# Stick-breaking attention: the transposed-weight copies are divided between the Scalar and Vector engines, and the Vector loop is reordered around its scans

A Trainium2 kernel in raw Bass, reviewed for correctness before it was run.

## The reference

~~~python
import math
import jax, jax.numpy as jnp
from jax import lax
import numpy as np
D_MODEL = 1024
BATCH = 1
SEQ = 2048
DEPTH = 1
DEC_BATCH = 1
DEC_SEQ = 32
PAST_LEN = 256
CHUNK = 64
N_META = 16
META_PAD = (-N_META) % CHUNK
HEAD_DIM = 64
A_HEADS = D_MODEL // 128
A_KV_HEADS = A_HEADS // 4
A_GROUP = A_HEADS // A_KV_HEADS
WINDOW = 128
WIN_CHUNKS = WINDOW // CHUNK
B_HEADS = D_MODEL // 256
SB_BLOCK = 128
C_HEADS = D_MODEL // 256
C_DK = HEAD_DIM
C_DV = HEAD_DIM
CONV_W = 4
GDN_CHUNK = 64
D_A = A_HEADS * HEAD_DIM
D_KV_A = A_KV_HEADS * HEAD_DIM
D_B = B_HEADS * HEAD_DIM
D_C = C_HEADS * C_DV
D_MIX = D_A + D_B + D_C
C_CONV = C_HEADS * (2 * C_DK + C_DV)
N_IN = D_A + 2 * D_KV_A + 3 * D_B + C_CONV + 2 * C_HEADS + D_MIX
RMS_EPS = 1e-6
NEG = -1e30
kernel_name = "hybrid_stream_swa_sb_gdn_step"
def rmsnorm(x, gain):
    xf = x.astype(jnp.float32)
    y = xf * lax.rsqrt(jnp.mean(xf * xf, axis=-1, keepdims=True) + RMS_EPS)
    return (y * gain.astype(jnp.float32)).astype(x.dtype)
def l2norm(x):
    return x * lax.rsqrt(jnp.sum(x * x, axis=-1, keepdims=True) + 1e-6)
def mixer_inputs(h, g_pre, w_in):
    b, t = h.shape[:2]
    u = jnp.einsum('btd,dn->btn', rmsnorm(h, g_pre), w_in)
    sizes = (D_A, D_KV_A, D_KV_A, D_B, D_B, D_B, C_CONV, C_HEADS, C_HEADS, D_MIX)
    cuts = [sum(sizes[:i + 1]) for i in range(len(sizes) - 1)]
    qa, ka, va, qb, kb, vb, xc, ac, bc, z = jnp.split(u, cuts, axis=-1)
    heads = lambda a, n: a.reshape(b, t, n, HEAD_DIM)
    return (heads(qa, A_HEADS), heads(ka, A_KV_HEADS), heads(va, A_KV_HEADS),
            heads(qb, B_HEADS), heads(kb, B_HEADS), heads(vb, B_HEADS), xc, ac, bc, z)
def mixer_output(h, o_a, o_b, o_c, z, g_post, w_out):
    o = jnp.concatenate([o_a, o_b, o_c], axis=-1) * jax.nn.silu(z)
    return h + rmsnorm(jnp.einsum('btm,md->btd', o, w_out), g_post)
def sink_attention(q, k, v, sinks, key_ok):
    s = jnp.einsum('bcqkgd,bcskd->bckgqs', q, k, preferred_element_type=jnp.float32) * (HEAD_DIM ** -0.5)
    s = jnp.where(key_ok[None, :, None, None, None, :], s, NEG)
    sink = jnp.broadcast_to(sinks.astype(jnp.float32).reshape(A_KV_HEADS, A_GROUP)[None, None, :, :, None, None],
                            s.shape[:-1] + (1,))
    p = jax.nn.softmax(jnp.concatenate([s, sink], axis=-1), axis=-1)[..., :-1]
    return jnp.einsum('bckgqs,bcskd->bcqkgd', p.astype(v.dtype), v)
def swa_prompt(q, k, v, sinks):
    b, t = q.shape[:2]
    n_c = (t + META_PAD) // CHUNK
    qc = jnp.pad(q, ((0, 0), (META_PAD, 0), (0, 0), (0, 0))).reshape(b, n_c, CHUNK, A_KV_HEADS, A_GROUP, HEAD_DIM)
    lead = META_PAD + WIN_CHUNKS * CHUNK
    to_chunks = lambda a: jnp.pad(a, ((0, 0), (lead, 0), (0, 0), (0, 0))).reshape(
        b, n_c + WIN_CHUNKS, CHUNK, A_KV_HEADS, HEAD_DIM)
    band = lambda a: jnp.concatenate([a[:, j:j + n_c] for j in range(WIN_CHUNKS + 1)], axis=2)
    k_band = band(to_chunks(k))
    v_band = band(to_chunks(v))
    ok = (jnp.arange((n_c + WIN_CHUNKS) * CHUNK) >= lead).reshape(n_c + WIN_CHUNKS, CHUNK)
    ok = jnp.concatenate([ok[j:j + n_c] for j in range(WIN_CHUNKS + 1)], axis=1)
    o = sink_attention(qc, k_band, v_band, sinks, ok)
    return o.reshape(b, n_c * CHUNK, D_A)[:, META_PAD:]
def swa_sample(q, k, v, cache_k, cache_v, sinks):
    b, t = q.shape[:2]
    n_keep = cache_k.shape[1]
    k_all = jnp.concatenate([cache_k, k], axis=1)
    v_all = jnp.concatenate([cache_v, v], axis=1)
    ok = jnp.ones((1, k_all.shape[1]), dtype=bool)
    o = sink_attention(q.reshape(b, 1, t, A_KV_HEADS, A_GROUP, HEAD_DIM), k_all[:, None], v_all[:, None], sinks, ok)
    return o.reshape(b, t, D_A), k_all[:, -n_keep:], v_all[:, -n_keep:]
def stick_breaking(q, k, v, q_pos, k_pos):
    z = jnp.einsum('bqhd,bkhd->bhqk', q, k, preferred_element_type=jnp.float32) * (HEAD_DIM ** -0.5)
    visible = k_pos[None, :] < q_pos[:, None]
    log_beta = jax.nn.log_sigmoid(z)
    log_keep = jnp.where(visible, jax.nn.log_sigmoid(-z), 0.0)
    later = lax.cumsum(log_keep, axis=3, reverse=True) - log_keep
    w = jnp.where(visible, jnp.exp(log_beta + later), 0.0)
    return jnp.einsum('bhqk,bkhd->bqhd', w.astype(v.dtype), v)
def sb_prompt(q, k, v):
    b, t = q.shape[:2]
    n_blk = -(-t // SB_BLOCK)
    pad = n_blk * SB_BLOCK - t
    pz = lambda a: jnp.pad(a, ((0, 0), (0, pad), (0, 0), (0, 0)))
    qp, kp, vp = pz(q), pz(k), pz(v)
    pos = jnp.arange(n_blk * SB_BLOCK)
    q_blocks = qp.reshape(b, n_blk, SB_BLOCK, B_HEADS, HEAD_DIM).transpose(1, 0, 2, 3, 4)
    o = lax.map(lambda a: stick_breaking(a[0], kp, vp, a[1], pos), (q_blocks, pos.reshape(n_blk, SB_BLOCK)))
    return o.transpose(1, 0, 2, 3, 4).reshape(b, n_blk * SB_BLOCK, D_B)[:, :t]
def sb_sample(q, k, v, cache_k, cache_v):
    b, t = q.shape[:2]
    past = cache_k.shape[1]
    k_all = jnp.concatenate([cache_k, k], axis=1)
    v_all = jnp.concatenate([cache_v, v], axis=1)
    o = stick_breaking(q, k_all, v_all, past + jnp.arange(t), jnp.arange(past + t))
    return o.reshape(b, t, D_B)
def depthwise_causal_conv(x_hist, w):
    return lax.conv_general_dilated(x_hist, w.astype(x_hist.dtype)[:, None, :], window_strides=(1,),
                                    padding='VALID', dimension_numbers=('NWC', 'WIO', 'NWC'),
                                    feature_group_count=w.shape[1])
def gated_delta_chunked(q, k, v, g, beta, s0, blk):
    b, t, h, _ = q.shape
    n = t // blk
    to_blocks = lambda a: a.reshape(b, n, blk, h, -1).transpose(1, 0, 3, 2, 4)
    q, k, v = to_blocks(q), to_blocks(k), to_blocks(v)
    g = to_blocks(g[..., None])[..., 0]
    beta = to_blocks(beta[..., None])[..., 0]
    gc = jnp.cumsum(g, axis=-1)
    incl = jnp.tril(jnp.ones((blk, blk), dtype=bool))
    strict = jnp.tril(jnp.ones((blk, blk), dtype=bool), -1)
    decay = jnp.exp(jnp.where(incl, gc[..., :, None] - gc[..., None, :], NEG))
    kb = k * beta[..., None]
    a_mat = jnp.where(strict, jnp.einsum('nbhid,nbhjd->nbhij', kb, k) * decay, 0.0)
    rhs = jnp.concatenate([v * beta[..., None], kb * jnp.exp(gc)[..., None]], axis=-1)
    sol = lax.linalg.triangular_solve(a_mat + jnp.eye(blk, dtype=jnp.float32), rhs, left_side=True,
                                      lower=True, unit_diagonal=True)
    u, w = sol[..., :C_DV], sol[..., C_DV:]
    qk = jnp.einsum('nbhid,nbhjd->nbhij', q, k) * decay
    q_dec = q * jnp.exp(gc)[..., None]
    k_dec = k * jnp.exp(gc[..., -1:] - gc)[..., None]
    g_last = jnp.exp(gc[..., -1])
    def step(s, xs):
        u_i, w_i, qk_i, qd_i, kd_i, gl_i = xs
        v_new = u_i - jnp.einsum('bhik,bhkv->bhiv', w_i, s)
        o_i = jnp.einsum('bhik,bhkv->bhiv', qd_i, s) + jnp.einsum('bhij,bhjv->bhiv', qk_i, v_new)
        s = s * gl_i[..., None, None] + jnp.einsum('bhik,bhiv->bhkv', kd_i, v_new)
        return s, o_i
    s, o = lax.scan(step, s0, (u, w, qk, q_dec, k_dec, g_last))
    return o.transpose(1, 0, 3, 2, 4).reshape(b, t, h, C_DV), s
def gdn_mixer(x_raw, a_raw, b_raw, conv_hist, s0, conv_w, a_log, dt_bias, o_norm):
    b, t = x_raw.shape[:2]
    hist = jnp.concatenate([conv_hist.astype(x_raw.dtype), x_raw], axis=1)
    new_hist = hist[:, -(CONV_W - 1):]
    y = jax.nn.silu(depthwise_causal_conv(hist, conv_w)).astype(jnp.float32)
    q, k, v = jnp.split(y, [C_HEADS * C_DK, 2 * C_HEADS * C_DK], axis=-1)
    q = l2norm(q.reshape(b, t, C_HEADS, C_DK)) * (C_DK ** -0.5)
    k = l2norm(k.reshape(b, t, C_HEADS, C_DK))
    v = v.reshape(b, t, C_HEADS, C_DV)
    g = -jnp.exp(a_log.astype(jnp.float32)) * jax.nn.softplus(a_raw.astype(jnp.float32) + dt_bias.astype(jnp.float32))
    beta = jax.nn.sigmoid(b_raw.astype(jnp.float32))
    blk = min(GDN_CHUNK, t)
    pad = (-t) % blk
    padt = lambda a: jnp.pad(a, ((0, 0), (0, pad)) + ((0, 0),) * (a.ndim - 2))
    o, s = gated_delta_chunked(padt(q), padt(k), padt(v), padt(g), padt(beta), s0.astype(jnp.float32), blk)
    o = rmsnorm(o[:, :t], o_norm)
    return o.reshape(b, t, D_C).astype(x_raw.dtype), new_hist, s
def setup_inputs(seed: int = 0) -> dict:
    key = jax.random.key(seed)
    ks = jax.random.split(key, 20)
    f32 = jnp.float32
    win_rows = min(WINDOW, PAST_LEN)
    nrm = lambda k, shape, scale: scale * jax.random.normal(k, shape, f32)
    dt = jnp.exp(jax.random.uniform(ks[15], (DEPTH, C_HEADS), f32, math.log(1e-3), math.log(1e-1)))
    return {
        'x_prompt': nrm(ks[0], (BATCH, SEQ, D_MODEL), 1.0),
        'x_sample': nrm(ks[1], (DEC_BATCH, DEC_SEQ, D_MODEL), 1.0),
        'cache_a_k': nrm(ks[2], (DEPTH, DEC_BATCH, win_rows, A_KV_HEADS, HEAD_DIM), 1.0),
        'cache_a_v': nrm(ks[3], (DEPTH, DEC_BATCH, win_rows, A_KV_HEADS, HEAD_DIM), 1.0),
        'cache_b_k': nrm(ks[4], (DEPTH, DEC_BATCH, PAST_LEN, B_HEADS, HEAD_DIM), 1.0),
        'cache_b_v': nrm(ks[5], (DEPTH, DEC_BATCH, PAST_LEN, B_HEADS, HEAD_DIM), 1.0),
        'state_c_conv': nrm(ks[6], (DEPTH, DEC_BATCH, CONV_W - 1, C_CONV), 1.0),
        'state_c_ssm': nrm(ks[7], (DEPTH, DEC_BATCH, C_HEADS, C_DK, C_DV), 0.1),
        'meta_tokens': nrm(ks[8], (N_META, D_MODEL), 1.0),
        'norm_pre': 1.0 + nrm(ks[9], (DEPTH, D_MODEL), 0.02),
        'norm_post': 1.0 + nrm(ks[10], (DEPTH, D_MODEL), 0.02),
        'w_in': nrm(ks[11], (DEPTH, D_MODEL, N_IN), D_MODEL ** -0.5),
        'w_out': nrm(ks[12], (DEPTH, D_MIX, D_MODEL), D_MIX ** -0.5),
        'sinks_a': nrm(ks[13], (DEPTH, A_HEADS), 0.5),
        'conv_c': nrm(ks[14], (DEPTH, CONV_W, C_CONV), CONV_W ** -0.5),
        'a_log_c': jnp.log(jax.random.uniform(ks[16], (DEPTH, C_HEADS), f32, 1.0, 16.0)),
        'dt_bias_c': dt + jnp.log(-jnp.expm1(-dt)),
        'onorm_c': 1.0 + nrm(ks[17], (DEPTH, C_DV), 0.02),
    }
def reference(x_prompt, x_sample, cache_a_k, cache_a_v, cache_b_k, cache_b_v, state_c_conv, state_c_ssm,
              meta_tokens, norm_pre, norm_post, w_in, w_out, sinks_a, conv_c, a_log_c, dt_bias_c, onorm_c):
    bp = x_prompt.shape[0]
    win_rows = cache_a_k.shape[2]
    hp = jnp.concatenate([jnp.broadcast_to(meta_tokens.astype(x_prompt.dtype)[None], (bp, N_META, D_MODEL)),
                          x_prompt], axis=1)
    hs = x_sample
    p_ak, p_av, p_bk, p_bv, p_cc, p_cs = [], [], [], [], [], []
    s_ak, s_av, s_bk, s_bv, s_cc, s_cs = [], [], [], [], [], []
    for l in range(DEPTH):
        qa, ka, va, qb, kb, vb, xc, ac, bc, z = mixer_inputs(hp, norm_pre[l], w_in[l])
        o_a = swa_prompt(qa, ka, va, sinks_a[l])
        o_b = sb_prompt(qb, kb, vb)
        o_c, conv_new, ssm_new = gdn_mixer(xc, ac, bc, jnp.zeros((bp, CONV_W - 1, C_CONV), xc.dtype),
                                           jnp.zeros((bp, C_HEADS, C_DK, C_DV), jnp.float32),
                                           conv_c[l], a_log_c[l], dt_bias_c[l], onorm_c[l])
        hp = mixer_output(hp, o_a, o_b, o_c, z, norm_post[l], w_out[l])
        p_ak.append(ka[:, -win_rows:])
        p_av.append(va[:, -win_rows:])
        p_bk.append(kb)
        p_bv.append(vb)
        p_cc.append(conv_new)
        p_cs.append(ssm_new)
        qa, ka, va, qb, kb, vb, xc, ac, bc, z = mixer_inputs(hs, norm_pre[l], w_in[l])
        o_a, ak_new, av_new = swa_sample(qa, ka, va, cache_a_k[l], cache_a_v[l], sinks_a[l])
        o_b = sb_sample(qb, kb, vb, cache_b_k[l], cache_b_v[l])
        o_c, conv_new, ssm_new = gdn_mixer(xc, ac, bc, state_c_conv[l], state_c_ssm[l],
                                           conv_c[l], a_log_c[l], dt_bias_c[l], onorm_c[l])
        hs = mixer_output(hs, o_a, o_b, o_c, z, norm_post[l], w_out[l])
        s_ak.append(ak_new)
        s_av.append(av_new)
        s_bk.append(kb)
        s_bv.append(vb)
        s_cc.append(conv_new)
        s_cs.append(ssm_new)
    y_prompt = hp[:, N_META:]
    y_sample = hs
    p_a_k, p_a_v = jnp.stack(p_ak), jnp.stack(p_av)
    p_b_k, p_b_v = jnp.stack(p_bk), jnp.stack(p_bv)
    p_c_conv, p_c_ssm = jnp.stack(p_cc), jnp.stack(p_cs)
    s_a_k, s_a_v = jnp.stack(s_ak), jnp.stack(s_av)
    s_b_k, s_b_v = jnp.stack(s_bk), jnp.stack(s_bv)
    s_c_conv, s_c_ssm = jnp.stack(s_cc), jnp.stack(s_cs)
    return (y_prompt, y_sample, p_a_k, p_a_v, p_b_k, p_b_v, p_c_conv, p_c_ssm,
            s_a_k, s_a_v, s_b_k, s_b_v, s_c_conv, s_c_ssm)
_drawn_inputs = setup_inputs
def setup_inputs(seed=0):
    import zlib
    import numpy as np
    out = dict(_drawn_inputs(seed))
    spreads = {}
    factors = {}
    for name, (base, spread) in spreads.items():
        noise = np.random.default_rng([zlib.crc32(name.encode()), seed]).standard_normal(out[name].shape)
        drawn = base * np.exp(spread * noise) if base else spread * noise
        out[name] = __import__('jax').numpy.asarray(drawn.astype(out[name].dtype))
    for name, factor in factors.items():
        out[name] = (out[name] * factor).astype(out[name].dtype)
    return out
~~~

## The kernel before

This version passed the check below.

Parts that the change does not touch are left out, as marked.

~~~python
from contextlib import ExitStack
import numpy as np
import concourse.bass as bass
from concourse import mybir
F32 = mybir.dt.float32
F32R = mybir.dt.float32r
BF16 = mybir.dt.bfloat16
ALU = mybir.AluOpType
ACT = mybir.ActivationFunctionType
AX = mybir.AxisListType
P = 128
D = 1024
KT = D // P
SEQ, NMETA, NSAMP, PAST, WIN = 2048, 16, 32, 256, 128
CH = 64
HD = 64
PAD = CH - NMETA
ROW0 = CH
SROW = ROW0 + SEQ
TILES = -(-(SROW + NSAMP) // P)
T = TILES * P
LAST = TILES - 1
SP0 = SROW - LAST * P
AH, AKV, BH, CHD = 8, 2, 4, 4
AG = AH // AKV
QA, KA, VA, QB, KB, VB, XC = 0, 512, 640, 768, 1024, 1280, 1536
AB, ZZ = 2304, 2312
VAW, VBW, ABW = 128, 256, 8
RV = VAW + VBW + ABW
SCALE = HD ** -0.5
NEG = -1e30
LN_EXP = "natural_log_exp_and_others"
BLOCKS = [(512 * b, min(512, T - 512 * b)) for b in range(-(-T // 512))]
NBLK = len(BLOCKS)
SWAPPED = 3
BT = 3
CW = BT * P
CBLOCKS = [(CW * b, min(CW, T - CW * b)) for b in range(-(-T // CW))]
NB = len(CBLOCKS)
SBLOCKS = [(max(PAD, CW * b), min(CW * (b + 1), SROW + NSAMP) - max(PAD, CW * b)) for b in range(NB)]
RAWZ = KT
LEVELS = 6
C_ID, C_TRI, C_BLK, C_LO, C_HI = 0, 128, 256, 384, 512
C_CTRI, C_CID, C_LVL = 640, 640 + CH, 640 + 2 * CH
C_EPS = C_LVL + LEVELS * CH
C_ONE = C_EPS + 1
NCF = C_EPS + 2
M_ID, M_DT, M_A0, M_A1, M_A, M_B = 0, 128, 192, 320, 576, 832
NCB = M_B + 128
# ... lines 50 to 76 left out
def stream_layer(nc, io):
    top = ExitStack()
    with top:
# ... lines 80 to 84 left out
        def sb(name, shape, dt=F32, st=top):
            return st.enter_context(nc.sbuf_tensor(fresh(name), shape, dt))
        def pb(name, shape, st):
            return st.enter_context(nc.psum_tensor(fresh(name), shape, F32))
        def sem(name, st):
            return nc.alloc_semaphore(name=fresh(name))
# ... lines 91 to 110 left out
        def rows_and_conv(cx, acc, side, begun):
            NC = 6
            UNITS = NC * NB
            QK = 4
            W4 = 4 * TILES
            CHUNKS = 2 + NC
            BESIDE = {UNITS: (0, 1), UNITS + 1: (2, 3), UNITS + 2: (4,), UNITS + 3: (5,), UNITS + 4: (6,), UNITS + 5: (7,)}
            KEEPS = {UNITS + 2: (1, 2, 3), UNITS + 3: (4,), UNITS + 4: (5, 6), UNITS + 5: (7,)}
            STORES = {UNITS + 1: (0,), UNITS + 2: (1, 2), UNITS + 3: (3,), UNITS + 4: (4,), UNITS + 5: (5,), UNITS + 6: (6, 7)}
            assert begun == 8
            with ExitStack() as st:
# ... lines 122 to 161 left out
                xp = io["x_prompt"][0]
                flat = lambda ap: ap.rearrange("p t h -> p (t h)")
                staging = (flat(y_odd[:, :, :]), flat(sg))
                gate_x, gate_t, gate_u, gate_g = (ga[:, n] for n in range(4))
# ... lines 166 to 184 left out
                with nc.Block() as block:
                    @block.sync
                    def _(sp):
# ... lines 188 to 247 left out
                        for par in range(2):
                            sp.dma_start(cx["S"][par * CH:par * CH + CH, 1],
                                         io["state_c_ssm"][0, 0].rearrange("(a b) k v -> b k a v", b=2)[par]).then_inc(s0_in, 16)
                        rows = lambda name: io[name][0, 0].rearrange("t h d -> t (h d)")
                        b0 = slice(VAW, VAW + VBW)
                        stores = [(rows("p_b_v")[0:NMETA, :], vrow[PAD:CH, 0, b0]),
# ... lines 254 to 262 left out
                        for q in range(UNITS + NC + 1):
                            n = tile_at(q)
                            if n is not None and n + 2 < TILES:
                                load_x(n + 2)
                            if q % 2 and tile_at(q - 1) is not None:
                                store_split(tile_at(q - 1))
                            b, i = divmod(q, NC)
# ... lines 270 to 332 left out
                    def _(act):
# ... lines 334 to 341 left out
                        def split_high(n):
                            b, (s, part) = n // BT, in_block(n)
                            act.wait_ge(kept, 2 * n + 2)
                            if b >= 2:
                                act.wait_ge(acc_ready, NC * (b - 1))
                                act.wait_ge(split_out[n % (2 * BT)], 32 * (n // (2 * BT)))
                            act.activation(h_hi[:, s, :, part], hf, ACT.Copy).then_inc(high, 1)
                        def weights_high(j):
                            act.wait_ge(w_raw_in[j % 2], 48 * (j // 2 + 1))
                            hi, _ = split_weights(j)
                            act.activation(hi, raw_weights(j), ACT.Copy).then_inc(w_high, 1)
                        def keep_raw(u):
                            b, c, w = unit(u)
# ... lines 355 to 361 left out
                            if u > UNITS - NC + 1:
                                act.wait_ge(conv_done, u - 1 - (UNITS - NC))
                            act.activation(raw[:, u % 2, 0:3], halo[:, c, :], ACT.Copy).then_inc(raw_kept, 1)
                            act.wait_ge(acc_ready, u + 1)
                            act.activation(raw[:, u % 2, 3:3 + w], acc[:, u % 2, 0:w], ACT.Copy).then_inc(raw_kept, 1)
                            if b == 1:
                                act.wait_ge(w_low, CHUNKS)
                            if b >= 2:
                                act.wait_ge(cv_out[c], 16 * (b - 1))
                            if u == 0:
                                act.wait_ge(vectors_kept, 2)
                            act.activation(y[b % 2][:, c, 0:w], acc[:, u % 2, 0:w], ACT.Copy, scale=taps[:, c, 3:4]).then_inc(tapped, 1)
                        def sigmoid(u):
                            b, c, w = unit(u)
# ... lines 376 to 423 left out
                        for q in range(UNITS + NC):
# ... lines 425 to 433 left out
                            n = tile_at(q)
                            if n is not None:
                                split_high(n)
                                if n + 1 < TILES:
# ... lines 438 to 449 left out
                    def _(dve):
# ... lines 451 to 546 left out
                        for q in range(UNITS + NC):
# ... lines 548 to 551 left out
                            n = tile_at(q)
                            if n is not None:
                                keep(n)
                            if 1 <= q <= UNITS:
                                taps_of(q - 1)
                            if UNITS - NC < q <= UNITS:
                                side.split_low(dve, q - 1 - (UNITS - NC))
                            if n is not None:
                                split_low(n)
                                if n + 1 < TILES:
# ... lines 562 to 576 left out
                    def _(pe):
# ... lines 578 to 627 left out
                        for q in range(UNITS + NC):
                            n = tile_at(q)
                            if n is not None:
                                turn(n)
                            if q < UNITS:
                                conv(q)
                            if q % 2 and tile_at(q - 1) is not None:
                                row(tile_at(q - 1))
                            for n in BESIDE.get(q, ()):
# ... lines 637 to 652 left out
        class SideProjection:
            def __init__(self, st, acc, tiles, sizes):
# ... lines 655 to 663 left out
                for size in sizes:
                    here = [at_hand[1 - recent], at_hand[recent]] if first == 0 else [at_hand[recent], at_hand[1 - recent]]
                    for b in here + [b for b in range(NB) if b not in here]:
                        step = len(self.step_end)
                        if b in at_hand.values():
# ... lines 669 to 712 left out
            def split_high(self, act, t):
                act.wait_ge(self.w_in_slot[t % 2], 32 * (t // 2 + 1))
                act.activation(self.w[:, self.slot[t], 0], self.raw[:, t % 2], ACT.Copy).then_inc(self.w_high, 1)
            def split_low(self, dve, t):
                dve.wait_ge(self.w_high, t + 1)
                w = self.w[:, self.slot[t]]
                dve.tensor_tensor(w[:, 1], self.raw[:, t % 2], w[:, 0].bitcast(F32), ALU.subtract).then_inc(self.w_low, 1)
            def keep(self, act, n):
                width = SBLOCKS[self.order[n][1]][1]
                act.wait_ge(self.acc_ready, n + 1)
                if n >= 2:
                    act.wait_ge(self.stored[n % 2], 16 * (n // 2))
                act.activation(self.stage[:, n % 2, 0:width], self.acc[:, n % 2, 0:width], ACT.Copy).then_inc(self.staged, 1)
                if n in self.splits_after:
                    self.split_high(act, self.splits_after[n])
# ... lines 728 to 759 left out
        def delta_net(cx, side, begun):
            with ExitStack() as st:
# ... lines 762 to 792 left out
                (tg_ready, dec_ready, dec_done, rows_ready, v_kept, rows_kept, kq_ready, at_ready, qk_ready, level,
                 xt0_ready, x_turned, xh_kept, y_ready, y_kept, z_ready, x_new, xt_ready, ks_ready, r_ready, vn_ready, vn_kept,
                 ds_ready, state_ready, o_ready, o_sum, o_squared, o_rss, o_ln, o_rstd, o_scaled, o_normed, ot_ready, ot_kept,
                 onorm_in, out_done, o_part, tile_in, o_stored) = (sem(n, st) for n in names)
                lvl = lambda l: cf[:, C_LVL + l * CH:C_LVL + (l + 1) * CH]
                by_bank = lambda ap: ap.rearrange("p (a b) i -> p b a i", b=2)
                part = lambda b: slice(b * CH, (b + 1) * CH)
                cols = lambda m: slice(m * P, (m + 1) * P)
                NL = LEVELS - 1
                S = cx["S"]
                POINTS = [8, 6] + [4, 1] * 5 + [4]
                PER = sum(POINTS)
                FIRST = [[KT * begun + m * PER + sum(POINTS[:p]) for p in range(len(POINTS))] for m in range(TILES + 1)]
# ... lines 806 to 812 left out
                with nc.Block() as block:
# ... lines 814 to 860 left out
                    def _(pe):
# ... lines 862 to 963 left out
                        for m in range(TILES + 1):
# ... lines 965 to 988 left out
                            beside(m, 1)
                            invert(1, [lambda: new_values(c)], [lambda: update_state(c)])
                            invert(2, [lambda: read_state(c + 1), lambda: outputs(c)], [lambda: new_values(c + 1)])
                            invert(3, [lambda: update_state(c + 1)], [lambda: outputs(c + 1)])
                            invert(4)
                            invert(5)
# ... lines 995 to 998 left out
                    def _(act):
                        def keep_turned(m, l):
                            keep_beside(m, (2 * l,))
                            act.wait_ge(x_turned, NL * m + l)
                            act.activation(xh[:, :, :, :].rearrange("p a c i -> p (a c i)"), b_xh.rearrange("p a i -> p (a i)"), ACT.Copy).then_inc(xh_kept, 1)
                            keep_beside(m, (2 * l + 1,))
                        def keep_beside(m, points):
# ... lines 1006 to 1017 left out
                        for m in range(TILES + 1):
                            if m < TILES:
# ... lines 1020 to 1026 left out
                                if m >= 2:
                                    act.wait_ge(r_ready, 8 * (m - 1))
                                act.activation(vr[:, m % 2], b_dr[:, 2:4, :].rearrange("p a (b v) -> p (a b) v", b=2), ACT.Copy).then_inc(v_kept, 1)
                                if m + 1 < TILES:
                                    load_tile(m + 1)
# ... lines 1032 to 1044 left out
                            if m:
                                act.wait_ge(ot_ready, m)
                                if m >= 2:
                                    act.wait_ge(o_stored, 16 * (m - 1))
                                act.activation(o_stage, b_ot.rearrange("p (a t) -> p a t", a=2), ACT.Copy).then_inc(ot_kept, 1)
                                act.wait_ge(ot_kept, m)
                                act.dma_start(mix[6:8, :, cols(m - 1)].rearrange("k p t -> p k t"), o_stage).then_inc(o_stored, 16)
                        act.wait_ge(o_stored, 16 * TILES)
                    @block.vector
                    def _(dve):
                        flat = lambda ap: ap.rearrange("p h i -> p (h i)")
                        def products(m):
                            dve.wait_ge(kq_ready, m + 1)
# ... lines 1058 to 1188 left out
        def window_attention():
            with ExitStack() as st:
# ... lines 1191 to 1211 left out
                PIECES = [0, 1, 4, 8, 12, TILES]
# ... lines 1213 to 1216 left out
                N = len(units)
# ... lines 1218 to 1229 left out
                with nc.Block() as block:
# ... lines 1231 to 1258 left out
                    def _(pe):
                        def scores(n):
                            m, s = units[n]
                            R, K = rows_of(m), keys(m)
# ... lines 1263 to 1283 left out
                        def turn(n):
                            m, s = units[n]
                            R = rows_of(m)
# ... lines 1287 to 1295 left out
                        def values(n):
                            m, s = units[n]
                            R = rows_of(m)
# ... lines 1299 to 1325 left out
                    def _(act):
                        def exps(n):
                            m, s = units[n]
                            R, K = rows_of(m), keys(m)
# ... lines 1330 to 1337 left out
                        def keep(n):
                            m, s = units[n]
                            R = rows_of(m)
                            act.wait_ge(pt_ready, n + 1)
                            if n >= 2:
                                act.wait_ge(o_ready, n - 1)
                            act.activation(pt[:, n % 2, 0, :, 0:R], b_pt[:, 0, :, 0:R], ACT.Copy).then_inc(pt_kept_act, 1)
                        for n in range(N + 2):
                            if n >= 2:
# ... lines 1347 to 1350 left out
                    def _(pool):
# ... lines 1352 to 1360 left out
                        for n, (m, s) in enumerate(units):
                            if s == 0 and m >= 1:
                                value_differences(m - 1)
                            R, K = rows_of(m), keys(m)
# ... lines 1365 to 1369 left out
                    def _(dve):
                        dve.wait_ge(sink_in, 16)
                        for s in range(2):
                            pairs = lambda ap: ap.rearrange("p (j g) -> p j g", j=AKV)
                            of = pairs(sink[:, :])[:, :, 2 * s:2 * s + 2]
                            dve.tensor_scalar(pairs(nsink[:, s, :]), of, -1.0, None, ALU.mult).then_inc(nsink_ready, 1)
                            dve.tensor_copy(pairs(psink[:, s, :]), of).then_inc(nsink_ready, 1)
                        dve.wait_ge(nsink_ready, 4)
                        def bias(n):
                            m, s = units[n]
                            R, K = rows_of(m), keys(m)
# ... lines 1381 to 1389 left out
                        def norm(n):
                            m, s = units[n]
                            R, K = rows_of(m), keys(m)
# ... lines 1393 to 1399 left out
                        def keep(n):
                            m, s = units[n]
                            R = rows_of(m)
# ... lines 1403 to 1428 left out
        def stick_breaking():
            KC = 512
            TAIL = 12
            QS, KS = 0, 4
            with ExitStack() as st:
# ... lines 1434 to 1454 left out
                for m in range(TILES + 1):
                    for a in range(2):
# ... lines 1457 to 1459 left out
                        L = (m + 1) * P
                        for k0 in range((L - 1) // KC * KC, -1, -KC):
                            steps.append((m, a, k0, min(KC, L - k0), k0 + KC >= L, k0 == 0))
                N = len(steps)
# ... lines 1464 to 1467 left out
                HALF_ROW = (T + 1) // 2
# ... lines 1469 to 1472 left out
                def columns(s):
                    return row_base(s) + steps[s][2], row_base(s) + steps[s][2] + steps[s][3] + 1
                prod_free = []
                for s in range(N):
                    lo, hi = columns(s)
                    prod_free.append(max([e + 1 for e in range(s) if rowno[e] != rowno[s] and columns(e)[0] < hi and lo < columns(e)[1]], default=0))
                GROUPS = -(-TILES // 2)
                krow_turned, krow_kept, krow_out = sem("krow_turned", st), sem("krow_kept", st), [sem(f"krow_out{i}", st) for i in range(2)]
# ... lines 1481 to 1495 left out
                def keep_weights(eng, s, hh, copy):
# ... lines 1497 to 1499 left out
                    R = rows_of(steps[s][0])
# ... lines 1501 to 1508 left out
                with nc.Block() as block:
# ... lines 1510 to 1537 left out
                    def _(pe):
                        def scores(s):
                            m, a, k0, nk, first, last_ = steps[s]
                            R = rows_of(m)
# ... lines 1542 to 1556 left out
                            else:
                                for hh in range(2):
                                    half = slice(hh * CH, hh * CH + CH)
                                    last = pe.matmul(b_z[0:R, s % 2, hh, 0:nk], reg[half, QS + a, q0:q0 + R], reg[half, KS + a, k0:k0 + nk],
                                                     start=True, stop=not masks, skip_group_check=True)
                            for hh in range(2):
                                for n, (at, mask) in enumerate(masks):
                                    w = min(P, nk - at)
                                    last = pe.matmul(b_z[0:R, s % 2, hh, at:at + w], identb[0:R, 0:R], cb[0:R, mask:mask + w], start=False,
                                                     stop=(n == len(masks) - 1), skip_group_check=True)
                            last.then_inc(z_ready, 1)
                        def turn(s):
                            R, c0 = rows_of(steps[s][0]), row_base(s) + steps[s][2]
                            for hh in range(2):
                                pe.wait_ge(prod_ready, 2 * s + hh + 1)
                                if s >= 1:
                                    pe.wait_ge(wt_kept[hh], s)
                                for t, (_, part, at) in enumerate(key_tiles(s, hh)):
                                    kn = part.stop - part.start
                                    last = pe.transpose(b_w[0:kn, hh, t, 0:R], prod[0:R, hh, c0 + at:c0 + at + kn], ident[0:R, 0:R])
                                last.then_inc(wt_ready, 1)
                        def values(s):
                            m, a, k0, nk, first, last_ = steps[s]
                            R = rows_of(m)
                            pe.wait_ge(wt_kept0, s + 1)
                            pe.wait_ge(wt_kept1, s + 1)
                            if first and rowno[s] >= 1:
                                pe.wait_ge(o_kept, rowno[s])
                            if m == TILES:
                                pe.wait_ge(vc_done, 1)
                            heads = [key_tiles(s, hh) for hh in range(2)]
                            for t in range(len(heads[0])):
                                for hh in range(2):
                                    v, part, at = heads[hh][t]
                                    last = pe.matmul(b_o[hh * CH:hh * CH + CH, 0:R], v, wt[part, s % 2, hh, t, 0:R],
                                                     start=(first and t == 0), stop=(last_ and t == len(heads[0]) - 1))
                            last.then_inc(o_ready, 1)
                        def turn_keys(g):
                            if g:
                                pe.wait_ge(krow_kept, g)
                            else:
                                pe.wait_ge(vend_kept, 1)
                            for m in key_group(g):
                                for a in range(2):
                                    at = (m % 2) * VBW + a * P
                                    last = pe.transpose(b_k[:, at:at + P], reg[:, KS + a, m * P:(m + 1) * P], ident)
                            last.then_inc(krow_turned, 1)
                        for s in range(N + 3):
                            if s < N:
                                scores(s)
                            if s == 0:
                                for a in range(2):
                                    last = pe.transpose(b_k[:, a * (TILES + 1):(a + 1) * (TILES + 1)], vends[0:TILES + 1, a * P:(a + 1) * P],
                                                        ident[0:TILES + 1, 0:TILES + 1])
                                last.then_inc(vend_ready, 1)
                                pe.wait_ge(cache_in, 64)
                                for a in range(2):
                                    for t in range(2):
                                        last = pe.transpose(b_w[:, 0, 2 * a + t, :], kc[:, t, a * P:(a + 1) * P], ident)
                                last.then_inc(turned, 1)
                            if s == 2:
                                pe.wait_ge(kct_kept, 1)
                            if 2 <= s < N + 2:
                                turn(s - 2)
                            if s < N:
                                if 0 <= s - (N - TAIL) < GROUPS:
                                    turn_keys(s - (N - TAIL))
                            if s >= 3:
                                values(s - 3)
                    @block.scalar
                    def _(act):
                        def sigmoids(s):
                            m, a, k0, nk, first, last_ = steps[s]
                            R = rows_of(m)
                            act.wait_ge(z_ready, s + 1)
                            if s >= 2:
                                act.wait_ge(prod_ready, 2 * (s - 1))
                            act.activation(keepb[0:R, s % 2, :, 0:nk], b_z[0:R, s % 2, :, 0:nk], ACT.Sigmoid, scale=-SCALE).then_inc(keep_ready, 1)
                        def keep_keys(g):
                            act.wait_ge(krow_turned, g + 1)
                            if g >= 2:
                                act.wait_ge(krow_out[g % 2], krow_transfers(g % 2, g))
                            width = VBW * len(key_group(g))
                            act.activation(krow[:, g % 2, 0:width], b_k[:, 0:width], ACT.Copy).then_inc(krow_kept, 1)
                        for s in range(N + 2):
                            if s < N:
                                sigmoids(s)
                            if s >= 2:
                                for hh in range(2):
                                    keep_weights(act, s - 2, hh, lambda o, i: act.activation(o, i, ACT.Copy))
                            if s < N:
                                if 0 <= s - (N - TAIL) < GROUPS:
                                    keep_keys(s - (N - TAIL))
                    @block.gpsimd
                    def _(pool):
                        def store_outputs(b, tiles_done):
                            c0, w = BLOCKS[b]
                            pool.wait_ge(o_kept, 2 * tiles_done)
                            pool.dma_start(mix[4:6, :, c0:c0 + w].rearrange("k p t -> p k t"), reg[:, QS:QS + 2, c0:c0 + w]).then_inc(o_stored, 16)
                        pool.memset(vcprev[0:1, 0, :], 0.0).then_inc(first_zero, 1)
                        for b in range(NBLK - 1):
                            store_outputs(b, 4 * (b + 1))
                        store_outputs(NBLK - 1, TILES + 1)
                        pool.wait_ge(o_stored, 16 * NBLK)
                    @block.vector
                    def _(dve):
                        def open_row(s):
                            m, a, k0, nk, first, last_ = steps[s]
                            R, c0 = rows_of(m), row_base(s) + k0
                            if prod_free[s]:
                                dve.wait_ge(wt_ready, 2 * prod_free[s])
                            if first:
                                dve.memset(prod[0:R, :, c0 + nk:c0 + nk + 1], 1.0).then_inc(one_ready, 1)
                                dve.wait_ge(one_ready, rowno[s] + 1)
                            else:
                                dve.wait_ge(prod_ready, 2 * s)
                            dve.wait_ge(keep_ready, s + 1)
                        def scan(s, hh):
                            m, a, k0, nk, first, last_ = steps[s]
                            R, c0 = rows_of(m), row_base(s) + k0
                            kv = keepb[0:R, s % 2, hh, 0:nk][:, ::-1]
                            dve.tensor_tensor_scan(prod[0:R, hh, c0:c0 + nk][:, ::-1], kv, kv, prod[0:R, hh, c0 + nk:c0 + nk + 1],
                                                   ALU.mult, ALU.bypass).then_inc(prod_ready, 1)
                        def keep_out(row):
                            m, a = row // 2, row % 2
                            q0, cnt = (SROW, NSAMP) if m == TILES else (m * P, SP0 if m == LAST else P)
                            dve.tensor_scalar(reg[:, QS + a, q0:q0 + cnt], b_o[:, 0:cnt], vend[:, a, m:m + 1], None, ALU.add).then_inc(o_kept, 1)
                        for s in range(N + 4):
                            if s == 1:
                                dve.wait_ge(turned, 1)
                                dve.tensor_copy(kcT[:, :, :], b_w[:, 0, :, :].rearrange("p (a t) k -> p a (t k)", a=2)).then_inc(kct_kept, 1)
                                dve.wait_ge(vend_ready, 1)
                                dve.tensor_copy(vend[:, :, :], b_k[:, 0:2 * (TILES + 1)].rearrange("p (a m) -> p a m", a=2)).then_inc(vend_kept, 1)
                                dve.wait_ge(cache_in, 64)
                                dve.wait_ge(first_zero, 1)
                                dve.tensor_tensor(vc[:, :, :], vcprev[:, :, :], vc[:, :, :], ALU.subtract).then_inc(vc_done, 1)
                                dve.wait_ge(vend_kept, 1)
                            if s >= 4 and steps[s - 4][5]:
                                dve.wait_ge(o_ready, s - 3)
                                keep_out(rowno[s - 4])
                            if s < N:
                                open_row(s)
                                for hh in range(2):
                                    scan(s, hh)
        def output():
            with ExitStack() as st:
                whi, wlo = (sb(n, [P, KT, D], F32R, st=st) for n in ("whi", "wlo"))
                mhi, mlo = (sb(n, [P, 3, KT, P], F32R, st=st) for n in ("mhi", "mlo"))
                zsig = sb("zsig", [P, 3, RAWZ, P], st=st)
                gpost = sb("gpost", [P, D], st=st)
                xres = sb("xres", [P, 3, D], st=st)
                ssq, lnv, rstd = (sb(n, [P, 3], st=st) for n in ("ssq", "lnv", "rstd"))
                yy = sb("yy", [P, 3, D], st=st)
                b_y = pb("b_y", [P, 3, D], st)
                mix_in, x_in, y_out = ([sem(f"{n}{i}", st) for i in range(3)] for n in ("mix_in", "x_in", "y_out"))
                names = "gpost_in w_hi w_lo z_sig z_gated gated m_hi m_lo y_ready sq_done ln_done rstd_done normed summed".split()
                (gpost_in, w_hi, w_lo, z_sig, z_gated, gated, m_hi, m_lo, y_ready, sq_done, ln_done, rstd_done, normed,
                 summed) = (sem(n, st) for n in names)
                xp, yp = io["x_prompt"][0], io["y_prompt"][0]
                LOOPS = (TILES - 8) // 3
                SPLIT0 = 5
                mixed, gates = (sb(n, [P, 3, KT, P], st=st) for n in ("mixed", "gates"))
                mtile = lambda s: mixed[:, s]
                ztile = lambda s, k: gates[:, s, 0:k, :]
                exact = lambda n: isinstance(n, int)
                def rows(ap, n, base):
                    return ap[bass.ds(n * P + base, P), :]
                def steps(eng, step):
                    def written_out(n):
                        step(lambda d: (n + d, (n + d) % 3, (n + d) // 3), lambda d: n + d < TILES)
                    for n in range(3):
                        written_out(n)
                    with eng.Fori(0, LOOPS) as i:
                        for u in range(3):
                            step(lambda d: (3 * i + (u + 3 + d), (u + d) % 3, i + (1 + (u + d) // 3)), lambda d: True)
                    for n in range(3 * LOOPS + 3, TILES):
                        written_out(n)
                def reuse(eng, semaphore, n):
                    if not exact(n) or n >= 3:
                        eng.wait_ge(semaphore, n - 2)
                with nc.Block() as block:
                    @block.sync
                    def _(sp):
                        def load(n, s, q):
                            c = slice(n * P, (n + 1) * P) if exact(n) else bass.ds(n * P, P)
                            reuse(sp, m_lo, n)
                            sp.dma_start(mtile(s), mix[:, :, c].rearrange("k p t -> p k t")).then_inc(mix_in[s], 16)
                            sp.dma_start(ztile(s, KT), sz[:, :, c].rearrange("k p t -> p k t")).then_inc(mix_in[s], 16)
                            reuse(sp, summed, n)
                            if exact(n) and n == 0:
                                sp.dma_start(xres[CH:P, s, :], xp[0:CH, :]).then_inc(x_in[s], 32)
                            elif exact(n) and n == LAST:
                                sp.dma_start(xres[0:SP0, s, :], xp[SEQ - SP0:SEQ, :]).then_inc(x_in[s], 16)
                                sp.dma_start(xres[SP0:SP0 + NSAMP, s, :], io["x_sample"][0]).then_inc(x_in[s], 16)
                            else:
                                sp.dma_start(xres[:, s, :], rows(xp, n, -CH)).then_inc(x_in[s], 32)
                        def step(ahead, has):
                            n, s, q = ahead(0)
                            if exact(n) and n == 1:
                                sp.dma_start(gpost[:, :], io["norm_post"].to_broadcast([P, D])).then_inc(gpost_in, 16)
                            load(n, s, q)
                        steps(sp, step)
                    @block.tensor
                    def _(pe):
                        def step(ahead, has):
                            n, s, q = ahead(0)
                            pe.wait_ge(m_lo, n + 1)
                            reuse(pe, normed, n)
                            for c in range(2):
                                cols = slice(c * 512, (c + 1) * 512)
                                for k in range(KT):
                                    if exact(n) and n == 0 and c == 0:
                                        pe.wait_ge(w_lo, k + 1)
                                    for p, (m_, w_) in enumerate(((mhi, whi), (mhi, wlo), (mlo, whi))):
                                        last = pe.matmul(b_y[:, s, cols], m_[:, s, k, :], w_[:, k, cols],
                                                         start=(k == 0 and p == 0), stop=(k == KT - 1 and p == 2))
                            last.then_inc(y_ready, 1)
                        steps(pe, step)
                    @block.scalar
                    def _(act):
                        def z_sigmoid(n, s, q):
                            act.wait_ge(mix_in[s], 32 * q + 32)
                            reuse(act, z_gated, n)
                            act.activation(zsig[:, s], ztile(s, RAWZ), ACT.Sigmoid).then_inc(z_sig, 1)
                        def high(n, s, q):
                            act.wait_ge(gated, n + 1)
                            reuse(act, y_ready, n)
                            act.activation(mhi[:, s], mtile(s), ACT.Copy).then_inc(m_hi, 1)
                        def inverse_rms(n, s, q):
                            act.wait_ge(y_ready, n + 1)
                            if not exact(n) or n >= 3:
                                act.wait_ge(y_out[s], 32 * q)
                            act.activation(yy[:, s], b_y[:, s, :], ACT.Square, accum_out=ssq[:, s:s + 1]).then_inc(sq_done, 1)
# ... lines 1790 to 1799 left out
                        for k in range(KT):
                            act.activation(whi[:, k, :], w_raw[:, k, :], ACT.Copy).then_inc(w_hi, 1)
                            if k == SPLIT0 - 1:
                                z_sigmoid(0, 0, 0)
# ... lines 1804 to 1868 left out
        cx["S"] = sb("cx_S", [P, 2, 2, HD], st=mixers)
        pair = lambda c0, g: [(c0 + g * HD, HD), (c0 + (AG + g) * HD, HD)]
        tile = lambda c0: [(c0, P)]
        qk_tiles = [pair(QA, g) for g in range(AG)] + [tile(c) for c in (KA, QB, QB + P, KB, KB + P)]
        z_tiles = [(segs, sz[n]) for n, segs in enumerate([pair(ZZ, g) for g in range(AG)] + [tile(ZZ + AH * HD + i * P) for i in range(4)])]
# ... lines 1874 to 1886 left out
_INS = ["x_prompt", "x_sample", "cache_a_k", "cache_a_v", "cache_b_k", "cache_b_v", "state_c_conv", "state_c_ssm", "meta_tokens",
        "norm_pre", "norm_post", "w_in", "w_out", "sinks_a", "conv_c", "a_log_c", "dt_bias_c", "onorm_c"]
_OUTS = [("y_prompt", (1, SEQ, D)), ("y_sample", (1, NSAMP, D)),
# ... lines 1890 to 1895 left out
def build(nc, arrays):
    io = {}
    for name, a in arrays.items():
        io[name] = nc.dram_tensor("in_" + name, a.shape, mybir.dt.from_np(a.dtype), kind="ExternalInput").ap()
    for name, shape in _OUTS:
        io[name] = nc.dram_tensor("out_" + name, shape, F32, kind="ExternalOutput").ap()
    for name, tiles in (("mix", KT), ("uT", 9), ("sz", KT), ("cv", 6)):
        io[name] = nc.dram_tensor(name + "_scratch", (tiles, P, T), F32, kind="Internal").ap()
    io["hs"] = nc.dram_tensor("hs_scratch", (2, KT, P, T), F32, kind="Internal").ap()
# ... lines 1905 to 1915 left out
~~~

## The change

In the stick-breaking phase the Scalar engine copied both heads' transposed weights from PSUM to SBUF, on top of all the sigmoids. The change leaves head 0's copy on the Scalar engine and gives head 1's to the Vector engine, normally between the two scans of a step. Where a step's product columns are freed only by a very recent transpose, the copy goes before the wait in `open_row`, so that this wait never depends on a copy that the Vector engine has yet to issue.

~~~diff
--- before.py
+++ after.py
@@ -1641,10 +1641,9 @@
                         for s in range(N + 2):
                             if s < N:
                                 sigmoids(s)
                             if s >= 2:
-                                for hh in range(2):
-                                    keep_weights(act, s - 2, hh, lambda o, i: act.activation(o, i, ACT.Copy))
+                                keep_weights(act, s - 2, 0, lambda o, i: act.activation(o, i, ACT.Copy))
                             if s < N:
                                 if 0 <= s - (N - TAIL) < GROUPS:
                                     keep_keys(s - (N - TAIL))
                     @block.gpsimd
@@ -1693,12 +1692,18 @@
                                 dve.wait_ge(vend_kept, 1)
                             if s >= 4 and steps[s - 4][5]:
                                 dve.wait_ge(o_ready, s - 3)
                                 keep_out(rowno[s - 4])
+                            copy_first = s < N and prod_free[s] >= s - 1
+                            if copy_first and s >= 2:
+                                keep_weights(dve, s - 2, 1, lambda o, i: dve.tensor_copy(o, i))
                             if s < N:
                                 open_row(s)
-                                for hh in range(2):
-                                    scan(s, hh)
+                                scan(s, 0)
+                            if 2 <= s < N + 2 and not copy_first:
+                                keep_weights(dve, s - 2, 1, lambda o, i: dve.tensor_copy(o, i))
+                            if s < N:
+                                scan(s, 1)
         def output():
             with ExitStack() as st:
                 whi, wlo = (sb(n, [P, KT, D], F32R, st=st) for n in ("whi", "wlo"))
                 mhi, mlo = (sb(n, [P, 3, KT, P], F32R, st=st) for n in ("mhi", "mlo"))
~~~

## The check

The check is the build for the chip, then a run in the instruction-level simulator with its race detector on. The run must end, and the outputs must be finite and agree with the reference within bounds. The ways it can end:

A. it passes
B. a data race: two accesses to the same memory (SBUF, PSUM or DRAM) that nothing orders, a PSUM bank conflict among them
C. a semaphore race: a wait that different increments can meet, or an increment or clear that is not ordered with a wait and can change what the wait sees
D. deadlock or hang: instructions wait on each other for ever, whether the build finds the cycle, the simulator stops, or the run times out
E. NaN or inf turns up in an output or on the way
F. wrong values: finite, but they differ from the reference by more than the check allows
G. a read of memory that was never written or still holds another tile's data, or an access out of bounds
H. the build refuses the kernel: no space, an operand or instruction that the hardware rules do not allow, or a check of the builder such as low-precision accumulation
I. the chip stops the program with an error

## The review, before the run

**Copies per step.** For `s < 2` neither arm runs. For `2 <= s < N`, exactly one of `if copy_first and s >= 2` and `if 2 <= s < N + 2 and not copy_first` runs. For `s = N` and `N + 1`, `copy_first` is False through `s < N and ...`, so the second arm runs. Steps 0 to N-1 are each copied once and in order. `prod_free[s]` is never indexed past N-1. The Vector loop reaches N+3, which is far enough.

**Deadlock, ordinary arm.** In iteration s, `open_row(s)` needs `keep_ready` s+1, hence `scores(s)` in Tensor iteration s. Before it, Tensor iteration s-1 runs `turn(s-3)` and `values(s-4)`. These need `wt_kept[1] >= s-3` and `wt_kept1 >= s-3`, both met by the Vector copy of step s-4 in iteration s-2. Here `prod_free[s] <= s-2`, so the `wt_ready` wait needs at most `turn(s-3)`, from the same Tensor iteration. The copy between the scans needs `turn(s-2)`, which needs the scans of s-2 and the copies of s-3, all earlier. It never needs `scan(s, 1)`.

**Deadlock, early arm.** `prod_free[s]` is at most s.
- At s, `open_row` waits for `turn(s-1)`, which waits on `pe.wait_ge(wt_kept[hh], s)`, here s-1. That is the Vector copy of s-2, issued just before `open_row`. Without the early arm this would be a cycle.
- `turn(s-1)` is also preceded by `scores(s+1)` and, in the iteration before it, by `values(s-3)`. The latter needs `wt_kept1 >= s-2` (Vector iteration s-1) and perhaps `o_kept`. The `keep_out` for a row ending at s-4 stands at the top of Vector iteration s, before the copy.
- The Scalar side needs `keep_weights(s-2, 0)` after `sigmoids(s)`. That sigmoid waits only for `z_ready` s+1, from `scores(s)`, and for `prod_ready` 2(s-1), the scans of s-2.

At s-1 the wait needs only `turn(s-2)`, so copying first is harmless.

**Tail.** `values(N-1)` needs `wt_kept1 >= N`, met by the copy in Vector iteration N+1. The last `keep_out` comes at N+3, after it.

**PSUM `b_w`.** It is indexed `[0:kn, hh, t, 0:R]`, and four 128-column fp32 tiles make 2 KiB, so each head has its own bank. The Scalar engine reads bank 0 and the Vector engine bank 1. Bank 1 is rewritten only after `wt_kept[1]`. The cache-key transposes use `b_w[:, 0, ...]` and are guarded by `kct_kept`. The PSUM page of the Trainium skill makes two engines on one bank and quadrant a collision; here the banks differ.

**SBUF `wt`.** The engines write disjoint `hh` slices. `values` waits for `wt_kept0` and `wt_kept1`, so a single writer engine was never assumed. Reuse of slot `s % 2` needs a wait on the copying engine that covers the `values` of two steps before, such as one on `o_ready`. That wait would be in the omitted body of `keep_weights`, which takes `eng` as a parameter. `values(s-4)` lies in Tensor iteration s-1, so such a wait cannot block.

**Semaphores.** Each `wt_kept[hh]` still has one producing engine. `prod_ready` still rises in the order scan 0, scan 1, so `2 * s + hh + 1` keeps its meaning. `wt_ready` is untouched.

**`prod` and `keepb`.** `open_row` still makes every wait before either scan. The copy between them touches neither buffer. The Scalar engine reuses `keepb` only after `prod_ready` 2(s-1).

**Operands and numerics.** `tensor_copy` from fp32 PSUM to SBUF is permitted on the Vector engine, and this phase already does one into `kcT`. The sample row's last keys may move from partitions 0:32 to 64:96; that has one input and 32-aligned starts. The copied values are the same.

**Least trust.** The omitted body of `keep_weights` deserves the least trust: its `o_ready` wait, and its increment if it issues several copies. It is written for any engine, and the waits around it fit one increment per step and head.

A 88%, B 3%, C 1.5%, D 3%, E 0.5%, F 1.5%, G 1%, H 1%, I 0.5%

Forecast: A

## The result

The version passed the check.

## An earlier try

An earlier version of this change deadlocked:

~~~text
DeadlockException: Deadlock detected!
simulate(): machine quiescent with 14 timeline(s) still parked — deadlock:
  core 0 I-14355: parked on SemWait { wait: SyncWait { sync_type: semaphore, id: 140, ant_name: Some("krow_kept_257"), wait_mode: sem_ge_imm, wait_value: Some(1), wait_reg: None }, receive_overhead_ns: 0 }
  core 0 I-14936: parked on DeviceAcquire { device: Engine { engine: PE, component: WAIT_STAGE }, role: OTHER, parts: DeviceParts { mask: 65535, mode: 0 } }
  core 0 I-14936: parked on SemWait { wait: SyncWait { sync_type: semaphore, id: 129, ant_name: Some("wt_kept1_246"), wait_mode: sem_ge_imm, wait_value: Some(23), wait_reg: None }, receive_overhead_ns: 29 }
  core 0 I-14937: parked on DeviceAcquire { device: Engine { engine: PE, component: WAIT_STAGE }, role: OTHER, parts: DeviceParts { mask: 65535, mode: 0 } }
  core 0 I-14938: parked on DeviceAcquire { device: Engine { engine: PE, component: WAIT_STAGE }, role: OTHER, parts: DeviceParts { mask: 65535, mode: 0 } }
  core 0 I-14939: parked on DeviceAcquire { device: Engine { engine: PE, component: WAIT_STAGE }, role: OTHER, parts: DeviceParts { mask: 65535, mode: 0 } }
[cut]
~~~

From that version to this one:

~~~diff
--- before.py
+++ after.py
@@ -1687,22 +1687,25 @@
                                 dve.wait_ge(vend_ready, 1)
                                 dve.tensor_copy(vend[:, :, :], b_k[:, 0:2 * (TILES + 1)].rearrange("p (a m) -> p a m", a=2)).then_inc(vend_kept, 1)
                                 dve.wait_ge(cache_in, 64)
                                 dve.wait_ge(first_zero, 1)
                                 dve.tensor_tensor(vc[:, :, :], vcprev[:, :, :], vc[:, :, :], ALU.subtract).then_inc(vc_done, 1)
                                 dve.wait_ge(vend_kept, 1)
                             if s >= 4 and steps[s - 4][5]:
                                 dve.wait_ge(o_ready, s - 3)
                                 keep_out(rowno[s - 4])
+                            copy_first = s < N and prod_free[s] >= s - 1
+                            if copy_first and s >= 2:
+                                keep_weights(dve, s - 2, 1, lambda o, i: dve.tensor_copy(o, i))
                             if s < N:
                                 open_row(s)
                                 scan(s, 0)
-                            if 2 <= s < N + 2:
+                            if 2 <= s < N + 2 and not copy_first:
                                 keep_weights(dve, s - 2, 1, lambda o, i: dve.tensor_copy(o, i))
                             if s < N:
                                 scan(s, 1)
         def output():
             with ExitStack() as st:
                 whi, wlo = (sb(n, [P, KT, D], F32R, st=st) for n in ("whi", "wlo"))
                 mhi, mlo = (sb(n, [P, 3, KT, P], F32R, st=st) for n in ("mhi", "mlo"))
                 zsig = sb("zsig", [P, 3, RAWZ, P], st=st)
                 gpost = sb("gpost", [P, D], st=st)
~~~

## Which parts matter

Each of these was run through the same check:

- the change without its part at lines 1645 to 1646 (from `for hh in range(2):`) of the kernel before: failed with a data race ("PsumBankConflict: PSUM bank conflict (core 0): Activation READ(b_w_223) and the earlier DVE READ(b_w_223) both use PSUM bank 5, partitions 0-31, and nothing orders them: the earlier instruction is DVE instruction #1237 and engine Activation is only synchronized with DVE instructions through #1231. Two engines may not access one 2048-byte PSUM bank within the same 32-partition quadrant at the same time, reads included and whether or not their bytes overlap (here partitions 0-127 on DVE and 0-127 on Activation): the bank is one single-ported RAM per partit")
- the change without its part at lines 1697 to 1700 (from `if s < N:`) of the kernel before: deadlocked ("DeadlockException: Deadlock detected! / simulate(): machine quiescent with 8 timeline(s) still parked — deadlock: /   core 0 I-14355: parked on SemWait { wait: SyncWait { sync_type: semaphore, id: 140, ant_name: Some("krow_kept_257"), wait_mode: sem_ge_imm, wait_value: Some(1), wait_reg: None }, receive_overhead_ns: 0 }")

## Why

**The early arm decides it.** In Vector trip s, `open_row(s)` comes before the ordinary-arm copy of step s-2. `open_row(s)` waits for `wt_ready` to reach `2 * prod_free[s]`. With `prod_free[s] = s`, that means `turn(s-1)` has finished. `turn(s-1)` for head 1 waits at `pe.wait_ge(wt_kept[hh], s)`, here s-1, which is the copy of step s-2.

If that copy stands after `open_row(s)`, the Vector engine waits on the Tensor engine, which waits on a copy later in the Vector engine's own stream. The line `copy_first = s < N and prod_free[s] >= s - 1` puts the copy ahead of the wait and breaks the cycle.

**The earlier try shows the cycle.** It had no early arm and stopped with a wait for `wt_kept1_246` at 23.
- In code order, Tensor trip 25 reaches `turn(23)` before `values(22)`, and both want 23. `turn(23)` is therefore the one stuck.
- It had already passed `prod_ready` 48, so Vector trip 23 was complete and trip 24 held the missing copy of step 22, after `open_row(24)`.
- The other printed waits in `open_row(24)` could be met. `turn(22)` was done, so only `wt_ready` 48 could block. That gives `prod_free[24] = 24`.
- The printed step loop agrees. Tiles 0 to 3 give 8 steps and tiles 4 to 7 give 16, so step 24 opens tile 8, whose 1152 columns exceed `HALF_ROW` = 1088. This assumes that the lines left out there add no steps before tile 8; the body of `row_base` is not shown.

The parked `krow_kept` wait is downstream. Its only printed increment is in `keep_keys`, which Scalar reaches from trip `N - TAIL` on.

**Why the early copy closes no cycle with Vector's own stream.** It needs `turn(s-2)`. From the Vector engine that needs the scans of s-2 (Vector trip s-2) and the copy of s-3 (Vector trip s-1), both earlier in the Vector stream. At `prod_free[s] = s - 1` the wait needs only `turn(s-2)`, so `>= s` should also do (not run).

**Each step is copied exactly once.** The arms are exclusive through `copy_first`. The guards `s >= 2` and `2 <= s < N + 2` cover steps 0 to N-1. In trips N and N+1 `copy_first` is False, so the second arm runs.

**One engine per head bank.** Scalar now copies head 0 only: `keep_weights(act, s - 2, 0, ...)`. The run that kept Scalar's two-head loop failed with a PSUM bank conflict between an Activation read and a DVE read of `b_w_223` in bank 5. Two unordered reads of one bank and quadrant suffice for a conflict. With one head per engine the race detector found nothing.

**The Vector copies are needed.** The run without the Vector part deadlocked. Without it nothing printed raises `wt_kept1`, so by the code `turn(1)`, in Tensor trip 3 before `values(0)`, would wait for 1. The printed tool line shows only the `krow_kept` waiter. That run removed copy and reordering together, so it says nothing of the placement between the scans.

**Not settled.** The body of `keep_weights` is not printed, so its `o_ready` wait and its single increment per copy are inferred from the waits around it and from the pass. The earlier try's log is cut and its printed lines do not show the Vector engine. No run shows whether the split is faster.

## On a chip

The PSUM page of the Trainium skill says that two engines on one bank and quadrant at the same time raise an error on the chip, reads against reads included; the pass says the two copies are ordered or in separate banks, and nothing shown is a chip run. Whether the Vector engine gains or loses time by the extra copies is also open, since no timing is shown.

## The review in hindsight

The forecast was right. The deciding step was the early-arm trace: "`open_row` waits for `turn(s-1)`, which waits on `pe.wait_ge(wt_kept[hh], s)`, here s-1. That is the Vector copy of s-2, issued just before `open_row`. Without the early arm this would be a cycle." The earlier try, which lacked the early arm, deadlocked on `wt_kept1` as that sentence predicts.

The bank argument also held. The review put the heads in separate banks and noted one engine on each; the run with Scalar still copying both heads shows what happens when two engines read one bank.

The review worked with a general s and did not look for a step at which the early arm is needed. The step loop and `HALF_ROW` suggest step 24, the first whose row exceeds half of `T`. Counting it would have suggested that the arm is needed there (the body of `row_base` is not printed), but the argument did not depend on it.

## What to carry to other kernels

When a copy moves to another engine, write down that engine's program order and look for any wait ahead of the copy that can be met only after it. Check the largest value such a wait can take: here, by the trace above, the ordinary order closes no cycle until step s depends on `turn(s-1)`. When PSUM reads are divided between engines, remove the old engine's read as well and give each engine its own bank or order the reads, because two unordered reads of one bank and quadrant already conflict.
